# A change to a kernel

A Trainium2 kernel in raw Bass. Each change is traced through the code before it is run; then its result is given, and at the end why.

## The inputs

From the reference program:

~~~python
D_MODEL = 1024
BATCH = 1
SEQ = 256
DEPTH = 2
CHUNK = 64
RET_HEADS = 4
RET_QK_DIM = D_MODEL // RET_HEADS
RET_V_WIDTH = 2 * D_MODEL
RET_V_DIM = RET_V_WIDTH // RET_HEADS
CONV_WIDTH = D_MODEL
CONV_KERNEL = 31
N_BRANCHES = 2
IN_COLS = 2 * D_MODEL + 2 * RET_V_WIDTH + 2 * CONV_WIDTH + N_BRANCHES * D_MODEL
SPLITS = (
    D_MODEL,
    2 * D_MODEL,
    2 * D_MODEL + RET_V_WIDTH,
    2 * D_MODEL + 2 * RET_V_WIDTH,
    2 * D_MODEL + 2 * RET_V_WIDTH + CONV_WIDTH,
    2 * D_MODEL + 2 * RET_V_WIDTH + 2 * CONV_WIDTH,
)
D_FF = 2816
N_EXPERTS = 8
TOP_K = 2
EXPERT_D_FF = 1408
N_DENSE = (DEPTH + 1) // 2
N_MOE = DEPTH // 2
ROPE_BASE = 10000.0
EPS = 1e-6
kernel_name = "hybrid_retention_conformer_moe_trunk"
_drawn_inputs = setup_inputs
def setup_inputs(seed: int = 0) -> dict:
    key = jax.random.key(seed)
    ks = jax.random.split(key, 24)
    f32 = jnp.float32
    D = D_MODEL
    def nrm(k, shape, fan_in):
        return jax.random.normal(k, shape, f32) * (fan_in ** -0.5)
    def gain(k, shape):
        return 1.0 + 0.01 * jax.random.normal(k, shape, f32)
    def small(k, shape):
        return 0.01 * jax.random.normal(k, shape, f32)
    return {
        "x": jax.random.normal(ks[0], (BATCH, SEQ, D), f32),
        "mix_norm": gain(ks[1], (DEPTH, D)),
        "w_in": nrm(ks[2], (DEPTH, D, IN_COLS), D),
        "b_gate": small(ks[3], (DEPTH, N_BRANCHES * D)),
        "conv_w": nrm(ks[4], (DEPTH, CONV_KERNEL, CONV_WIDTH), CONV_KERNEL),
        "conv_b": small(ks[5], (DEPTH, CONV_WIDTH)),
        "conv_ln_g": gain(ks[6], (DEPTH, CONV_WIDTH)),
        "conv_ln_b": small(ks[7], (DEPTH, CONV_WIDTH)),
        "w_ret_o": nrm(ks[8], (DEPTH, RET_V_WIDTH, D), RET_V_WIDTH),
        "w_conv_o": nrm(ks[9], (DEPTH, CONV_WIDTH, D), CONV_WIDTH),
        "b_conv_o": small(ks[10], (DEPTH, D)),
        "w_out": nrm(ks[11], (DEPTH, D, D), D),
        "ffn_norm": gain(ks[12], (DEPTH, D)),
        "dense_w1": nrm(ks[13], (N_DENSE, D, D_FF), D),
        "dense_w3": nrm(ks[14], (N_DENSE, D, D_FF), D),
        "dense_w2": nrm(ks[15], (N_DENSE, D_FF, D), D_FF),
        "moe_router": nrm(ks[16], (N_MOE, D, N_EXPERTS), D),
        "moe_w1": nrm(ks[17], (N_MOE, N_EXPERTS, D, EXPERT_D_FF), D),
        "moe_w3": nrm(ks[18], (N_MOE, N_EXPERTS, D, EXPERT_D_FF), D),
        "moe_w2": nrm(ks[19], (N_MOE, N_EXPERTS, EXPERT_D_FF, D), EXPERT_D_FF),
        "final_norm": gain(ks[20], (D,)),
    }
def setup_inputs(seed=0):
    import zlib
    import numpy as np
    out = dict(_drawn_inputs(seed))
    spreads = {}
    factors = {'mix_norm': 2.778,
     'b_gate': 8.0,
     'conv_b': 3.845,
     'conv_ln_g': 16.241,
     'conv_ln_b': 16.316,
     'final_norm': 34.851,
     'b_conv_o': 6.692,
     'ffn_norm': 6.305}
    for name, (base, spread) in spreads.items():
        noise = np.random.default_rng([zlib.crc32(name.encode()), seed]).standard_normal(out[name].shape)
        drawn = base * np.exp(spread * noise) if base else spread * noise
        out[name] = __import__('jax').numpy.asarray(drawn.astype(out[name].dtype))
    for name, factor in factors.items():
        out[name] = (out[name] * factor).astype(out[name].dtype)
    return out
~~~

## The kernel

This version passes the check below. Parts that the changes do not touch are left out, as marked.

~~~python
from contextlib import ExitStack
import numpy as np
import concourse.bass as bass
from concourse import mybir
P = 128
D = 1024
T = 256
DEPTH = 2
KC = D // P
TT = T // P
HEADS = 4
QKD = D // HEADS
VW = 2 * D
VD = VW // HEADS
VC = VW // P
CHUNK = 64
TAPS = 31
PAD = TAPS - 1
DFF = 2816
NEXP = 8
EFF = 1408
EPS = 1e-6
UNIT = 8 * P
RING = 4
MG_TAPS = (5, 3, 4, 4, 4, 4, 3, 4, 3, 1, 1, 1, 1, 1, 1, 1)
RO_TAPS = (1, 2, 2, 3)
LN_MEAN, LN_CENTER, LN_VAR = 3, 5, 9
N_GLU, N_QK, N_V, N_G, N_MG, N_RO, N_CO, N_WO = 16, 16, 16, 16, 16, 16, 8, 8
GLU0 = 0
QK0 = GLU0 + N_GLU
V0 = QK0 + N_QK
G0 = V0 + N_V
MG0 = G0 + N_G
RO0 = MG0 + N_MG
TAIL0 = RO0 + N_RO
TAIL = [("co", 0), ("co", 1), ("co", 2)] + [u for c in range(N_CO - 3) for u in (("wo", c), ("co", c + 3))] + \
    [("wo", 5), ("wo", 6), ("wo", 7)]
MIXER_UNITS = TAIL0 + N_CO + N_WO
DENSE_CHUNKS = DFF // P
LAYER0 = (0, MIXER_UNITS + 3 * DENSE_CHUNKS)
UNITS = LAYER0[1] + MIXER_UNITS
STAGE_END = (MIXER_UNITS, LAYER0[1], UNITS)
ITEMS_MOST = NEXP + (2 * T) // (P + 1)
GROUPS = (3, 3, 3, 2)
assert sum(GROUPS) * P == EFF
BLOCKS = (("w1", 0), ("w3", 0), ("w1", 1), ("w3", 1), ("w2", 0), ("w1", 2), ("w3", 2), ("w2", 1),
          ("w1", 3), ("w3", 3), ("w2", 2), ("w2", 3))
NB = len(BLOCKS)
TURN_AFTER = (2, 4, 7, 10)
BIG = max(GROUPS) * D
LAST = min(GROUPS) * D
BIG_OF = {b: i for i, b in enumerate(b for b in BLOCKS if b[1] < 3)}
LAST_OF = {b: i for i, b in enumerate(b for b in BLOCKS if b[1] == 3)}
CHOSE_AT = 12
BRAW, BSPLIT = 4, 3
F32 = mybir.dt.float32
F32R = mybir.dt.float32r
U32 = mybir.dt.uint32
ALU = mybir.AluOpType
ACT = mybir.ActivationFunctionType
SCW = T + P
C_IDENT = 0
C_VEC = C_IDENT + P
VECS = ("mix", "convb", "lng", "lnb", "bga", "bgb", "bco", "ffn")
C_FIN = C_VEC + DEPTH * len(VECS) * KC
C_SM = C_FIN + KC
C_LATER = C_SM + 3 + NEXP
C_ONES = C_LATER
C_CW = C_ONES + P
C_ROUT = C_CW + DEPTH * KC * TAPS
C_TRI = C_ROUT + KC * NEXP
C_IOTA = C_TRI + P
C_COS = C_IOTA + P
C_SIN = C_COS + 2 * T
C_DEC = C_SIN + 2 * T
C_END = C_DEC + HEADS * SCW
def build(nc, xt, wts, big, last_group, consts, out):
    with ExitStack() as ctx:
        def sem(name):
            return ctx.enter_context(nc.semaphore(name))
        base = [nc.sbuf_base + (-nc.sbuf_base) % 64]
        places = {}
        def sb(name, shape, dt=F32, over=None, skip=0):
            size = 4 * int(np.prod(shape[1:]))
            if over is None:
                at = base[0]
                base[0] += size + (-size) % 64
                places[name] = (at, size)
            else:
                at, room = places[over]
                at += skip
                assert skip + size <= room, name
            return nc.alloc_sbuf_tensor_at(name, shape, dt, offset=at)
        x = sb("x", [P, KC, T])
        hnh = sb("hnh", [P, KC, T], F32R)
        hnl = sb("hnl", [P, KC, T], F32R)
        raw = sb("raw", [P, RING, UNIT])
        whi = sb("whi", [P, RING, UNIT], F32R)
        wlo = sb("wlo", [P, RING, UNIT], F32R)
        prob = sb("prob", [P, HEADS, SCW])
        rsq = sb("rsq", [P, 2, 4, T])
        q = sb("q", [P, HEADS, 2 * T])
        k = sb("k", [P, HEADS, 2 * T])
        v = sb("v", [P, HEADS, TT, VD])
        rh = sb("rh", [P, VC, T], F32R)
        g = sb("g", [P, VC, T])
        mga = sb("mga", [P, KC, T])
        mgb = sb("mgb", [P, KC, T])
        up = sb("up", [P, KC, PAD + T])
        cv = sb("cv", [P, KC, T])
        con = sb("con", [P, C_END])
        mtmp = sb("mtmp", [P, 2, T])
        itl_room = sb("itl_room", [P, 2, 3, P])
        small = sb("small", [P, 256])
        uh = sb("uh", [P, KC, T], F32R, over="q")
        ul = sb("ul", [P, KC, T], F32R, over="k")
        rl = sb("rl", [P, VC, T], F32R, over="v")
# ... lines 118 to 134 left out
        def across(first, size):
            places[first + "+"] = (places[first][0], size)
            return first + "+"
# ... lines 138 to 156 left out
        pa = [ctx.enter_context(nc.psum_tensor(f"pa{i}", [P, 512], F32)) for i in range(4)]
        pb = [ctx.enter_context(nc.psum_tensor(f"pb{i}", [P, 512], F32)) for i in range(4)]
# ... lines 159 to 163 left out
        before = con[:, C_TRI:C_TRI + P]
# ... lines 165 to 169 left out
        def vec(l, what, c):
            at = C_VEC + (l * len(VECS) + VECS.index(what)) * KC + c
            return con[:, at:at + 1]
        def tap(l, c, t):
            at = C_CW + (l * KC + c) * TAPS + t
            return con[:, at:at + 1]
# ... lines 176 to 178 left out
        hi_done, lo_done, unit_done = sem("hi_done"), sem("lo_done"), sem("unit_done")
# ... lines 180 to 198 left out
        lact, uh_done, ul_done = sem("lact"), sem("uh_done"), sem("ul_done")
        gated_done, mstep, mh_done, ml_done = sem("gated_done"), sem("mstep"), sem("mh_done"), sem("ml_done")
        fs_done, f32_done, fh_done, fl_done = sem("fs_done"), sem("f32_done"), sem("fh_done"), sem("fl_done")
        blanded = [sem(f"blanded{i}") for i in range(BRAW)]
# ... lines 203 to 210 left out
        FF = DENSE_CHUNKS
        H1, H3, Y = pa[0], pa[1], pa[2:4]
        SCAT = (pb[0], pb[1], pb[2], Y[0])
        UP_AT = [BLOCKS.index(("w1", i)) for i in range(4)]
        def block_source(e, j):
            b = BLOCKS[j]
            if b[1] < 3:
                return big[e, BIG_OF[b]], BIG
            return last_group[e, LAST_OF[b]], LAST
        def cols(j):
            return GROUPS[BLOCKS[j][1]] * D
        def n_items(eng):
            eng.wait_ge(plan_done, 1)
            return eng.value_load(plan[0:1, 0:1], min_val=NEXP, max_val=ITEMS_MOST)
# ... lines 225 to 229 left out
            def load(u, slot):
                sp.dma_start(raw[:, slot, :], wts[u]).then_inc(landed[slot], 16)
# ... lines 232 to 243 left out
            def load_item(i, e):
                for j in range(NB):
                    sp.wait_ge(lo_done, i * NB + (UNITS + j - BRAW + 1))
                    src, w = block_source(e, j)
                    sp.dma_start(braw[:, j % BRAW, 0:w], src).then_inc(blanded[j % BRAW], 16)
# ... lines 249 to 263 left out
        def _(pool):
            nc.gpsimd.memset(up[:, :, 0:PAD], 0.0).then_inc(pad_zero, 1)
            pool.wait_ge(lact, KC)
            nc.gpsimd.memset(up[:, :, 0:PAD], 0.0).then_inc(pad_zero, 1)
        @block.scalar
        def _(act):
            def split_hi(u):
                if isinstance(u, int) and u >= UNITS:
                    return
                act.wait_ge(landed[u % RING], 16 * (u // RING + 1))
                if u >= RING:
                    act.wait_ge(unit_done, u - RING + 1)
                nc.scalar.copy(whi[:, u % RING, :], raw[:, u % RING, :]).then_inc(hi_done, 1)
            def norm(n):
                if n:
                    nc.scalar.activation(small[:, 0:1], eps, ACT.Sqrt)
                for c in range(4):
                    if n == 0:
                        act.wait_ge(x_in[c], 16)
                    else:
                        act.wait_ge(x_done, 4 * (n - 1) + c + 1)
                    nc.scalar.activation(xsq[:, 2 * c:2 * c + 2, :], x[:, 2 * c:2 * c + 2, :],
# ... lines 286 to 304 left out
            def mixer(l):
                U = LAYER0[l]
                def first_tap(c):
                    if l == 0 and c == 0:
                        act.wait_ge(con2_in, 16)
                    act.wait_ge(u_done, 8 * l + c + 1)
                    nc.scalar.activation(cv[:, c, :], up[:, c, 0:T], ACT.Identity, bias=vec(l, "convb", c),
                                         scale=tap(l, c, 0)).then_inc(tap0, 1)
# ... lines 313 to 332 left out
                def squares(h):
                    act.wait_ge(pv_done, 4 * l + h + 1)
                    if 4 * l + h >= 2:
                        act.wait_ge(rstat_done, 4 * l + h - 1)
                    for b in range(2):
                        nc.scalar.activation(rsq[:, h % 2, 2 * b:2 * b + 2, :], pb[b][:, :],
                                             ACT.Square).then_inc(rsq_done, 1)
# ... lines 340 to 346 left out
                def ret_hi(h):
                    act.wait_ge(rn_done, 4 * l + h + 1)
                    nc.scalar.copy(rh[:, 4 * h:4 * h + 4, :], g[:, 4 * h:4 * h + 4, :]).then_inc(rh_done, 1)
# ... lines 350 to 363 left out
                for j in range(N_RO):
                    split_hi(U + RO0 + j + 4)
                    if j == LN_CENTER:
                        for c in range(4):
                            act.wait_ge(lcen, 8 * l + 2 * c + 2)
                            nc.scalar.activation(lnsq[:, 2 * c:2 * c + 2, :], cv[:, 2 * c:2 * c + 2, :],
                                                 ACT.Square).then_inc(lsq, 1)
                    if j == LN_VAR:
                        act.wait_ge(lstat, l + 1)
                        nc.scalar.activation(root[:, :], pb[3][:, 0:T], ACT.Sqrt, bias=eps).then_inc(lrms, 1)
                    if LN_VAR < j <= LN_VAR + 4:
                        c = j - LN_VAR - 1
                        for cc in (2 * c, 2 * c + 1):
                            act.wait_ge(lnrm, 8 * l + cc + 1)
# ... lines 378 to 387 left out
            def ffn():
                U, F = MIXER_UNITS, DENSE_CHUNKS
# ... lines 390 to 402 left out
            def split_block(i, j):
                act.wait_ge(blanded[j % BRAW], i * (16 * NB // BRAW) + 16 * (j // BRAW + 1))
                act.wait_ge(unit_done, i * NB + (UNITS + j - BSPLIT + 1))
                w = cols(j % NB)
                nc.scalar.copy(bhi[:, j % BSPLIT, 0:w], braw[:, j % BRAW, 0:w]).then_inc(hi_done, 1)
            def tokens():
                for b in range(4):
                    act.wait_ge(tok_tr, b + 1)
                    nc.scalar.copy(hth[:, b // 2, (b % 2) * 512:(b % 2) * 512 + 512], pa[b][:, :]).then_inc(tokh_done, 1)
            def rows(i):
                act.wait_ge(gath_done, i + 1)
                nc.scalar.copy(slot_gate, pb[2][:, 0:1])
                for b in range(2):
                    nc.scalar.copy(xgh[:, 4 * b:4 * b + 4, :], pb[b][:, :]).then_inc(xgh_done, 1)
            def outputs(i):
                act.wait_ge(unit_done, i * NB + UNITS)
                for b in range(2):
                    nc.scalar.copy(ysh[:, b * 512:(b + 1) * 512], Y[b][:, :]).then_inc(yh_done, 1)
# ... lines 421 to 443 left out
                            act.wait_ge(trh_done, i * 4 + (gr + 1))
                            nc.scalar.copy(ith[:, gr % 2, 0:w, :], pb[3][:, 0:w * P]).then_inc(fh_done, 1)
                        if j == NB - 1:
                            outputs(i + 1)
                        split_block(i, j + BSPLIT)
                        if j == 10:
                            rows(i + 1)
                        if j == 1:
                            act.wait_ge(str_done, i + 1)
                            nc.scalar.copy(selt[:, :], pb[3][:, 0:T]).then_inc(st_done, 1)
            norm(0)
            mixer(0)
            norm(1)
            ffn()
            norm(2)
            mixer(1)
            norm(3)
            moe()
            norm(4)
        @block.vector
        def _(dve):
            def split_lo(u):
                if u >= UNITS:
                    return
                dve.wait_ge(hi_done, u + 1)
                if u >= RING:
                    dve.wait_ge(unit_done, u - RING + 1)
                nc.vector.tensor_tensor(wlo[:, u % RING, :], raw[:, u % RING, :],
                                        whi[:, u % RING, :].bitcast(F32), ALU.subtract).then_inc(lo_done, 1)
            def conv_ops(l, first, last):
                taps = TAPS - 1
                for n in range(first, min(last, KC * taps)):
                    c, t = 2 * (n // (2 * taps)) + n % 2, (n % (2 * taps)) // 2 + 1
                    if t == 1:
                        dve.wait_ge(tap0, KC * l + c + 1)
                    else:
                        dve.wait_ge(conv, l * KC * taps + n - 1)
                    nc.vector.scalar_tensor_tensor(out=cv[:, c, :], in0=up[:, c, t:t + T], scalar=tap(l, c, t),
                                                   in1=cv[:, c, :], op0=ALU.mult, op1=ALU.add).then_inc(conv, 1)
            def square_sum(n, c):
                dve.wait_ge(sq_done, 4 * n + c + 1)
                nc.vector.tensor_tensor(xsum[:, c, :], xsq[:, 2 * c, :], xsq[:, 2 * c + 1, :],
                                        ALU.add).then_inc(sum_done, 1)
            def add_outputs(k, units):
                for p in range(4):
                    if p >= 2:
                        square_sum(k + 1, p - 2)
                    if p < 3:
                        dve.wait_ge(acc_done, 3 * k + p + 1)
                    else:
                        dve.wait_ge(unit_done, units)
                    xx = x[:, 2 * p:2 * p + 2, :]
                    nc.vector.tensor_tensor(xx, pb[p][:, :].rearrange("p (c t) -> p c t", c=2), xx,
                                            ALU.add).then_inc(x_done, 1)
            def norm(n):
                for c in range(4):
                    if n == 0 or n == 4 or c >= 2:
                        square_sum(n, c)
                dve.wait_ge(rms_done, n + 1)
                nc.vector.reciprocal(small[:, 4:4 + TT], small[:, 2:2 + TT]).then_inc(inv_done, 1)
                if n <= len(STAGE_END):
                    split_lo(STAGE_END[n - 1] + 3 if n else 0)
                dve.wait_ge(bc_done, n + 1)
                last = n == 2 * DEPTH
                for c in range(KC):
                    gain = con[:, C_FIN + c:C_FIN + c + 1] if last else vec(n // 2, ("mix", "ffn")[n % 2], c)
                    nc.vector.scalar_tensor_tensor(out=(yout if last else hn32)[:, c, :], in0=x[:, c, :], scalar=gain,
                                                   in1=pa[3][:, 0:T], op0=ALU.mult, op1=ALU.mult).then_inc(
                                                       fin_done if last and c % 2 else n32_done, 1)
                if n >= 2 * DEPTH - 1:
                    return
                for c in range(4):
                    dve.wait_ge(nh_done, 8 * n + 2 * c + 2)
                    nc.vector.tensor_tensor(hnl[:, 2 * c:2 * c + 2, :], hn32[:, 2 * c:2 * c + 2, :],
                                            hnh[:, 2 * c:2 * c + 2, :].bitcast(F32), ALU.subtract).then_inc(nl_done, 1)
                if n == 0:
                    for u in range(1, 4):
                        split_lo(u)
            def mixer(l):
                U = LAYER0[l]
                for p in range(8):
                    if l == 0 and p == 2:
                        dve.wait_ge(con2_in, 16)
                    split_lo(U + GLU0 + 2 * p + 4)
                    dve.wait_ge(sig_done, 8 * l + p + 1)
                    if p == 0:
                        dve.wait_ge(pad_zero, l + 1)
                    nc.vector.tensor_tensor(up[:, p, PAD:], pa[p % 4][:, 0:T], sig[:, p % 2, :],
                                            ALU.mult).then_inc(u_done, 1)
                    split_lo(U + GLU0 + 2 * p + 5)
                    conv_ops(l, 6 * max(0, p - 2), 6 * max(0, p - 1))
                done = 36
                for p in range(8):
                    dst, h = (q, p) if p < 4 else (k, p - 4)
                    split_lo(U + QK0 + 2 * p + 4)
                    dve.wait_ge(unit_done, U + QK0 + 2 * p + 2)
                    if p >= 2 or l:
                        dve.wait_ge(qk_done, 2 * (8 * l + p - 1))
                    nc.vector.tensor_tensor(rot[:, p % 2, 0, :], pa[p % 4][:, :], cos2, ALU.mult).then_inc(rot_step, 1)
                    nc.vector.tensor_tensor(rot[:, p % 2, 1, :], pa[p % 4][:, :], sin2, ALU.mult).then_inc(rot_step, 1)
                    conv_ops(l, done, done + 2)
                    split_lo(U + QK0 + 2 * p + 5)
                    dve.wait_ge(rot_step, 2 * (8 * l + p + 1))
                    nc.vector.tensor_tensor(dst[:, h, 0:T], rot[:, p % 2, 0, 0:T], rot[:, p % 2, 1, T:],
                                            ALU.subtract).then_inc(qk_done, 1)
                    nc.vector.tensor_tensor(dst[:, h, T:], rot[:, p % 2, 1, 0:T], rot[:, p % 2, 0, T:],
                                            ALU.add).then_inc(qk_done, 1)
                    done += 2
                for j in range(N_V):
                    split_lo(U + V0 + j + 4)
                    conv_ops(l, done, done + 4 - (j % 4 == 3))
                    done += 4 - (j % 4 == 3)
                conv_ops(l, done, done + 8)
                done += 8
                for h in range(HEADS):
                    dve.wait_ge(score_done, 4 * l + h + 1)
                    nc.vector.tensor_tensor(prob[:, h, :], pb[h][:, 0:SCW], con[:, C_DEC + h * SCW:C_DEC + (h + 1) * SCW],
                                            ALU.mult).then_inc(prob_done, 1)
                def gate_r(h):
                    dve.wait_ge(pv_done, 4 * l + h + 1)
                    dve.wait_ge(g_done, 8 * l + 2 * h + 2)
                    for b in range(2):
                        c = 4 * h + 2 * b
                        dve.wait_ge(rsq_done, 8 * l + 2 * h + b + 1)
                        nc.vector.tensor_tensor(g[:, c:c + 2, :], pb[b][:, :].rearrange("p (c t) -> p c t", c=2),
                                                g[:, c:c + 2, :], ALU.mult).then_inc(rg_done, 1)
                    nc.vector.tensor_tensor(rsq[:, h % 2, 0:2, :], rsq[:, h % 2, 0:2, :], rsq[:, h % 2, 2:4, :],
                                            ALU.add).then_inc(rsum_done, 1)
                for p in range(8):
                    split_lo(U + G0 + 2 * p + 4)
                    conv_ops(l, done, done + 5)
                    done += 5
                    split_lo(U + G0 + 2 * p + 5)
                    conv_ops(l, done, done + 4)
                    done += 4
                    if p in (2, 4, 6):
                        gate_r((p - 2) // 2)
                def ret_norm(h):
                    dve.wait_ge(rbc_done, 4 * l + h + 1)
                    bc = pb[h // 2][:, (h % 2) * T:(h % 2) * T + T]
                    nc.vector.tensor_tensor(g[:, 4 * h:4 * h + 4, :], g[:, 4 * h:4 * h + 4, :],
                                            bc.rearrange("p (o t) -> p o t", o=1).broadcast_to([P, 4, T]),
                                            ALU.mult).then_inc(rn_done, 1)
                def ret_lo(h):
                    dve.wait_ge(rh_done, 4 * l + h + 1)
                    nc.vector.tensor_tensor(rl[:, 4 * h:4 * h + 4, :], g[:, 4 * h:4 * h + 4, :],
                                            rh[:, 4 * h:4 * h + 4, :].bitcast(F32), ALU.subtract).then_inc(rl_done, 1)
                for j in range(N_MG):
                    split_lo(U + MG0 + j + 4)
                    if j == 1:
                        gate_r(3)
                    if j == 6:
                        dve.wait_ge(rrms_done, l + 1)
                        nc.vector.reciprocal(small[:, 16:24], small[:, 8:16]).then_inc(rinv_done, 1)
                    if j in (9, 10, 12, 14):
                        ret_norm((9, 10, 12, 14).index(j))
                    if j in (11, 13, 15):
                        ret_lo((j - 11) // 2)
                    conv_ops(l, done, done + MG_TAPS[j])
                    done += MG_TAPS[j]
                def halves(src, done):
                    nc.vector.tensor_tensor(lsum[:, :, :], src[:, 0:4, :], src[:, 4:8, :], ALU.add).then_inc(done, 1)
                    dve.wait_ge(done, 2 * l + 1)
                    nc.vector.tensor_tensor(lsum[:, 0:2, :], lsum[:, 0:2, :], lsum[:, 2:4, :], ALU.add).then_inc(done, 1)
                for j in range(N_RO):
                    c = 2 * (j // 4) + j % 2
                    if j % 4 >= 2:
                        dve.wait_ge(unit_done, U + RO0 + j + 1)
                        if j == 2:
                            dve.wait_ge(mg_done, 8 * l + 8)
                        nc.vector.tensor_tensor(gated[:, c, :], pa[c % 4][:, 0:T],
                                                mga[:, c, :], ALU.mult).then_inc(gated_done, 1)
                    split_lo(U + RO0 + j + 4)
                    if j == 0:
                        ret_lo(3)
                    if j <= LN_MEAN:
                        last = KC * (TAPS - 1) if j == LN_MEAN else done + RO_TAPS[j]
                        conv_ops(l, done, last)
                        done = last
                    if j == LN_MEAN:
                        dve.wait_ge(conv, (l + 1) * KC * (TAPS - 1))
                        halves(cv, lsum1)
                    if j == LN_CENTER:
                        dve.wait_ge(lmean, l + 1)
                        for c in range(KC):
                            nc.vector.tensor_tensor(cv[:, c, :], cv[:, c, :], pb[2][:, 0:T], ALU.subtract).then_inc(lcen, 1)
                    if j == LN_CENTER + 1:
                        dve.wait_ge(lsq, 4 * l + 4)
                        halves(lnsq, lsum2)
                    if j == LN_VAR:
                        dve.wait_ge(lrms, l + 1)
                        nc.vector.reciprocal(inv[:, :], root[:, :]).then_inc(linv, 1)
                        dve.wait_ge(linv, l + 1)
                        for c in range(KC):
                            nc.vector.tensor_tensor(cv[:, c, :], cv[:, c, :], inv[:, :], ALU.mult).then_inc(lnrm, 1)
                    if LN_VAR + 1 < j <= LN_VAR + 5:
                        c = j - LN_VAR - 2
                        dve.wait_ge(uh_done, 4 * l + c + 1)
                        nc.vector.tensor_tensor(ul[:, 2 * c:2 * c + 2, :], cv[:, 2 * c:2 * c + 2, :],
                                                uh[:, 2 * c:2 * c + 2, :].bitcast(F32), ALU.subtract).then_inc(ul_done, 1)
                for n, (what, c) in enumerate(TAIL):
                    if what == "co":
                        m = 3 * (8 * l + c)
                        dve.wait_ge(unit_done, U + TAIL0 + n + 1)
                        nc.vector.scalar_tensor_tensor(out=mtmp[:, c % 2, :], in0=pa[c % 4][:, 0:T],
                                                       scalar=vec(l, "bco", c), in1=mgb[:, c, :], op0=ALU.add,
                                                       op1=ALU.mult).then_inc(mstep, 1)
                        dve.wait_ge(ul_done, 4 * l + 4)
                        dve.wait_ge(mstep, m + 1)
                        nc.vector.tensor_tensor(cv[:, c, :], mtmp[:, c % 2, :], gated[:, c, :], ALU.add).then_inc(mstep, 2)
                    if n < len(TAIL) - 1:
                        split_lo(U + TAIL0 + n + 4)
                    if what == "co":
                        dve.wait_ge(mh_done, 8 * l + c + 1)
                        nc.vector.tensor_tensor(ml[:, c, :], cv[:, c, :], mh[:, c, :].bitcast(F32),
                                                ALU.subtract).then_inc(ml_done, 1)
                add_outputs(2 * l, U + MIXER_UNITS)
            def ffn():
                U, F = MIXER_UNITS, DENSE_CHUNKS
                for f in range(F):
                    split_lo(U + 3 * f + 3 + (f == 0))
                    dve.wait_ge(fs_done, f + 1)
                    nc.vector.tensor_tensor(f32_[:, f % 2, :], fs[:, f % 2, :], pa[f % 4][:, T:2 * T],
                                            ALU.mult).then_inc(f32_done, 1)
                    if f:
# ... lines 669 to 674 left out
            def split_block(i, j):
                dve.wait_ge(hi_done, i * NB + (UNITS + j + 1))
                w = cols(j % NB)
                nc.vector.tensor_tensor(blo[:, j % BSPLIT, 0:w], braw[:, j % BRAW, 0:w],
                                        bhi[:, j % BSPLIT, 0:w].bitcast(F32), ALU.subtract).then_inc(lo_done, 1)
            def tokens():
                for b in range(4):
                    dve.wait_ge(tokh_done, b + 1)
                    at = slice((b % 2) * 512, (b % 2) * 512 + 512)
                    nc.vector.tensor_tensor(htl[:, b // 2, at], pa[b][:, :], hth[:, b // 2, at].bitcast(F32),
                                            ALU.subtract).then_inc(tokl_done, 1)
            def route():
                lg, mx, ix = small[:, 48:64], small[:, 84:100], small[:, 100:116].bitcast(U32)
                step = [0]
                def then(ins, wait=False):
                    ins.then_inc(top, 1)
                    step[0] += 1
                    if wait:
                        dve.wait_ge(top, step[0])
# ... lines 694 to 696 left out
                for t in range(TT):
                    then(nc.vector.max(mx[:, 8 * t:8 * t + 8], lg[:, 8 * t:8 * t + 8]), t == TT - 1)
                m = mx.rearrange("p (t e) -> p t e", t=TT)
                then(nc.vector.tensor_tensor(small[:, 76:78].rearrange("p (t o) -> p t o", o=1), m[:, :, 1:2],
# ... lines 701 to 743 left out
                pick(0)
                then(nc.vector.tensor_tensor_scan(rank, over, over, 0.0, ALU.add, ALU.max), True)
                pf = small[:, 240:244]
                then(nc.vector.tensor_scalar(pf[:, 0:1], rank[:, 7:8], float(NEXP), None, ALU.add))
# ... lines 748 to 761 left out
            def pick(i):
                for t in range(TT):
                    where = slot_of[:, i, t:t + 1] if isinstance(i, int) else \
                        slot_of[:, bass.ds(i, 1), t:t + 1].rearrange("p i t -> p (i t)")
                    nc.vector.tensor_scalar(sel[:, t, :], slot_no, where, None, ALU.is_equal).then_inc(chosen, 1)
            def rows(i):
                for b in range(2):
                    dve.wait_ge(xgh_done, i * 2 + (b + 1))
                    nc.vector.tensor_tensor(xgl[:, 4 * b:4 * b + 4, :], pb[b][:, :].rearrange("p (c s) -> p c s", c=4),
                                            xgh[:, 4 * b:4 * b + 4, :].bitcast(F32), ALU.subtract).then_inc(xgl_done, 1)
            def outputs(i):
                for b in range(2):
                    dve.wait_ge(yh_done, i * 2 + (b + 1))
                    at = slice(b * 512, (b + 1) * 512)
                    nc.vector.tensor_tensor(ysl[:, at], Y[b][:, :], ysh[:, at].bitcast(F32),
                                            ALU.subtract).then_inc(yl_done, 1)
            def accumulate(i, done):
                for p in range(4):
                    dve.wait_ge(scat_done, i * 4 + (p + 1))
                    xx = x[:, 2 * p:2 * p + 2, :]
                    nc.vector.tensor_tensor(xx, SCAT[p][:, :].rearrange("p (c t) -> p c t", c=2), xx,
                                            ALU.add).then_inc(done, 1)
            def moe():
                split_block(0, 0)
# ... lines 786 to 831 left out
        def _(pe):
            mm = nc.tensor.matmul
            def tiles(u, dst, xh, xl, first, last):
                s = u % RING
                pe.wait_ge(hi_done, u + 1)
                for i in range(8):
                    w = whi[:, s, i * P:(i + 1) * P]
                    mm(dst(i), w, xh(i), start=first(i), stop=False, skip_group_check=True)
                    mm(dst(i), w, xl(i), start=False, stop=False, skip_group_check=True)
                pe.wait_ge(lo_done, u + 1)
                for i in range(8):
                    ins = mm(dst(i), wlo[:, s, i * P:(i + 1) * P], xh(i), start=False, stop=last(i),
                             skip_group_check=True)
                ins.then_inc(unit_done, 1)
# ... lines 846 to 862 left out
            def into_all(u, ah, al, first, last):
                def dst(i):
                    return pb[i // 2][:, (i % 2) * T:(i % 2) * T + T]
# ... lines 866 to 872 left out
                for p in range(4):
                    for i in (2 * p, 2 * p + 1):
# ... lines 875 to 877 left out
                        ins = mm(dst(i), wlo[:, s, at], ah, start=False, stop=True, skip_group_check=True)
                    ins.then_inc(acc_done if p < 3 else unit_done, 1)
            def project(u, dst, ah, al, k0=0, first=True, last=True):
                tiles(u, lambda i: dst, lambda i: ah[:, k0 + i, :], lambda i: al[:, k0 + i, :],
                      first=lambda i: first and i == 0, last=lambda i: last and i == 7)
            def mean(dst, done):
                for c in range(2):
                    ins = mm(dst, mean_of, lsum[:, c, :], start=c == 0, stop=c == 1)
                ins.then_inc(done, 1)
            def spread(dst, per_token, done):
                for t in range(TT):
                    ins = mm(dst[:, t * P:(t + 1) * P], per_token[:, t:t + 1].broadcast_to([P, P]), ident,
                             start=True, stop=True)
                ins.then_inc(done, 1)
            def norm(n):
                if n == 0:
                    pe.wait_ge(con_in, 16)
                for c in range(4):
                    pe.wait_ge(sum_done, 4 * n + c + 1)
                    for t in range(TT):
                        ins = mm(pa[0][:, t:t + 1], xsum[:, c, t * P:(t + 1) * P], inv_d, start=c == 0 and t == 0,
                                 stop=c == 3, skip_group_check=True)
                ins.then_inc(stat_done, 1)
                pe.wait_ge(inv_done, n + 1)
                spread(pa[3][:, 0:T], small[:, 4:4 + TT], bc_done)
            def mixer(l):
                U = LAYER0[l]
                def half(j):
                    return pa[(j // 2) % 4][:, (j % 2) * T:(j % 2) * T + T]
                opening(U + GLU0, 2 * l, half)
                for j in range(4, N_GLU):
                    project(U + GLU0 + j, half(j), hnh, hnl)
                for j in range(N_QK):
                    project(U + QK0 + j, half(j), hnh, hnl)
                for cg in range(4):
                    for j in range(4):
                        u = U + V0 + 4 * cg + j
                        s = u % RING
                        pe.wait_ge(hi_done, u + 1)
                        for part in range(2):
                            if part:
                                pe.wait_ge(lo_done, u + 1)
                            for kk in range(2):
                                w = (wlo if part else whi)[:, s, kk * 512:(kk + 1) * 512]
                                for t in range(TT):
                                    dst = pa[(2 * cg + t) % 4][:, :]
                                    for a in ((hnh,) if part else (hnh, hnl)):
                                        ins = mm(dst, a[:, 2 * j + kk, t * P:(t + 1) * P], w,
                                                 start=j == 0 and kk == 0 and part == 0 and a is hnh,
                                                 stop=j == 3 and part == 1 and kk == 1, skip_group_check=True)
                        ins.then_inc(unit_done, 1)
                pe.wait_ge(qk_done, 16 * l + 16)
                for h in range(HEADS):
                    for t in range(TT):
                        n0, dst = t * P, pb[h][:, 0:T] if t == 0 else pb[h][:, T:SCW]
                        for c in range(2):
                            ins = mm(dst, k[:, h, c * T + t * P:c * T + (t + 1) * P], q[:, h, c * T + n0:(c + 1) * T],
                                     start=c == 0, stop=c == 1)
                    ins.then_inc(score_done, 1)
                def pv(h):
                    pe.wait_ge(prob_done, 4 * l + 4)
                    pe.wait_ge(v_done, 2 * (4 * l + h + 1))
                    if h:
                        pe.wait_ge(rg_done, 8 * l + 2 * h)
                        pe.wait_ge(rsq_done, 8 * l + 2 * h)
                    for e in range(4):
                        dst = pb[e // 2]
                        o = (e % 2) * T
                        mm(dst[:, o:o + T], v[:, h, 0, e * P:(e + 1) * P], prob[:, h, 0:T], start=True, stop=True)
                        ins = mm(dst[:, o + P:o + T], v[:, h, 1, e * P:(e + 1) * P], prob[:, h, T:SCW], start=False,
                                 stop=True, skip_group_check=True)
                    ins.then_inc(pv_done, 1)
                def rstat(h):
                    pe.wait_ge(rsum_done, 4 * l + h + 1)
                    for t in range(TT):
                        for c in range(2):
                            ins = mm(pb[2][:, 8 + 2 * h + t:9 + 2 * h + t], rsq[:, h % 2, c, t * P:(t + 1) * P], inv_v,
                                     start=c == 0, stop=c == 1)
                    ins.then_inc(rstat_done, 1)
                for p in range(8):
                    project(U + G0 + 2 * p, half(2 * p), hnh, hnl)
                    project(U + G0 + 2 * p + 1, half(2 * p + 1), hnh, hnl)
                    if p % 2:
                        pv(p // 2)
                    if p in (4, 6):
                        rstat((p - 4) // 2)
                for p in range(8):
                    project(U + MG0 + 2 * p, half(2 * p), hnh, hnl)
                    if p == 4:
                        pe.wait_ge(rg_done, 8 * l + 8)
                        pe.wait_ge(rsq_done, 8 * l + 8)
                        pe.wait_ge(rinv_done, l + 1)
                        for h in range(HEADS):
                            spread(pb[h // 2][:, (h % 2) * T:(h % 2) * T + T], small[:, 16 + 2 * h:18 + 2 * h], rbc_done)
                    project(U + MG0 + 2 * p + 1, half(2 * p + 1), hnh, hnl)
                    if p < 2:
                        rstat(2 + p)
                for j in range(N_RO):
                    c, part = 2 * (j // 4) + j % 2, (j % 4) // 2
                    if j in (0, 2):
                        pe.wait_ge(rh_done, 4 * l + 2 + j)
                        pe.wait_ge(rl_done, 4 * l + 2 + j)
                    project(U + RO0 + j, pa[c % 4][:, 0:T], rh, rl, k0=8 * part, first=part == 0, last=part == 1)
                    if j == LN_MEAN + 1:
                        pe.wait_ge(lsum1, 2 * l + 2)
                        mean(pb[2][:, 0:T], lmean)
                    if j == LN_VAR:
                        pe.wait_ge(lsum2, 2 * l + 2)
                        mean(pb[3][:, 0:T], lstat)
                pe.wait_ge(uh_done, 4 * l + 4)
                pe.wait_ge(ul_done, 4 * l + 4)
                for n, (what, c) in enumerate(TAIL):
                    u = U + TAIL0 + n
                    if what == "co":
                        if c >= 4:
                            pe.wait_ge(mstep, 3 * (8 * l + c - 4) + 1)
                        project(u, pa[c % 4][:, 0:T], uh, ul)
                    else:
                        pe.wait_ge(mh_done, 8 * l + c + 1)
                        pe.wait_ge(ml_done, 8 * l + c + 1)
                        into_all(u, mh[:, c, :], ml[:, c, :], first=c == 0, last=c == N_WO - 1)
            def ffn():
                U, F = MIXER_UNITS, DENSE_CHUNKS
                def down(f, u):
                    pe.wait_ge(fh_done, f + 1)
                    pe.wait_ge(fl_done, f + 1)
                    into_all(u, fhh[:, f % 4, :], fhl[:, f % 4, :], first=f == 0, last=f == F - 1)
                opening(U, 1, lambda j: pa[j // 2][:, (j % 2) * T:(j % 2) * T + T])
                for f in range(F + 1):
                    if 1 < f < F:
                        u = U + 3 * f - 1
                        project(u, pa[f % 4][:, 0:T], hnh, hnl)
                        project(u + 1, pa[f % 4][:, T:2 * T], hnh, hnl)
                    if f:
                        down(f - 1, U + 3 * f + 1 - (f == F) * 2)
            def route():
                for t in range(TT):
                    for c in range(KC):
                        if t == 0:
                            pe.wait_ge(n32_done, 8 * 3 + c + 1)
                        ins = mm(pb[2][:, 48 + 8 * t:56 + 8 * t], hn32[:, c, t * P:(t + 1) * P],
                                 con[:, C_ROUT + c * NEXP:C_ROUT + (c + 1) * NEXP], start=c == 0, stop=c == KC - 1)
                ins.then_inc(logit_done, 1)
                pe.wait_ge(x_done, 12)
                for b in range(4):
                    for i in range(4):
                        c = 4 * (b % 2) + i
                        ins = nc.tensor.transpose(pa[b][:, i * P:(i + 1) * P], hn32[:, c, (b // 2) * P:(b // 2 + 1) * P], ident)
                    ins.then_inc(tok_tr, 1)
                pe.wait_ge(top, CHOSE_AT)
                chose = small[:, 216:232]
                at = [pb[2][:, 64 + 8 * i:72 + 8 * i] for i in range(3)]
                mm(at[0], before, chose[:, 0:8], start=True, stop=True)
                mm(at[1], ones, chose[:, 0:8], start=True, stop=False)
                mm(at[1], before, chose[:, 8:16], start=False, stop=True)
                mm(at[2], ones, chose[:, 0:8], start=True, stop=False)
                mm(at[2], ones, chose[:, 8:16], start=False, stop=True).then_inc(pos_done, 1)
            def gather(i):
                for c in range(KC):
                    dst = pb[c // 4][:, (c % 4) * P:(c % 4 + 1) * P]
                    for t in range(TT):
                        mm(dst, hth[:, t, c * P:(c + 1) * P], sel[:, t, :], start=t == 0, stop=False)
                        mm(dst, htl[:, t, c * P:(c + 1) * P], sel[:, t, :], start=False, stop=t == TT - 1)
                for t in range(TT):
                    gate = gate_of[:, i, t:t + 1] if isinstance(i, int) else \
                        gate_of[:, bass.ds(i, 1), t:t + 1].rearrange("p i t -> p (i t)")
                    ins = mm(pb[2][:, 0:1], sel[:, t, :].bitcast(F32), gate, start=t == 0, stop=t == TT - 1)
                ins.then_inc(gath_done, 1)
            def scatter(i):
                pe.wait_ge(yh_done, i * 2 + 2)
                pe.wait_ge(yl_done, i * 2 + 2)
                pe.wait_ge(st_done, i + 1)
                for p in range(4):
                    for c in (2 * p, 2 * p + 1):
                        dst = SCAT[p][:, (c % 2) * T:(c % 2) * T + T]
                        mm(dst, ysh[:, c * P:(c + 1) * P], selt[:, :], start=True, stop=False)
                        ins = mm(dst, ysl[:, c * P:(c + 1) * P], selt[:, :], start=False, stop=True)
                    ins.then_inc(scat_done, 1)
            def block_up(i, j):
                s, w = j % BSPLIT, GROUPS[BLOCKS[j][1]] * P
                dst = (H1 if BLOCKS[j][0] == "w1" else H3)[:, 0:w]
                pe.wait_ge(hi_done, i * NB + (UNITS + j + 1))
                for c in range(KC):
                    mm(dst, xgh[:, c, :], bhi[:, s, c * w:(c + 1) * w], start=c == 0, stop=False)
                    mm(dst, xgl[:, c, :], bhi[:, s, c * w:(c + 1) * w], start=False, stop=False)
                pe.wait_ge(lo_done, i * NB + (UNITS + j + 1))
                for c in range(KC):
                    ins = mm(dst, xgh[:, c, :], blo[:, s, c * w:(c + 1) * w], start=False, stop=c == KC - 1)
                ins.then_inc(unit_done, 1)
            def block_down(i, j):
                s, gr = j % BSPLIT, BLOCKS[j][1]
                pe.wait_ge(fh_done, i * 4 + (FF + gr + 1))
                pe.wait_ge(fl_done, i * 4 + (FF + gr + 1))
                if gr == 0:
                    pe.wait_ge(x_acc, i * 4 + 4)
                pe.wait_ge(hi_done, i * NB + (UNITS + j + 1))
                for part in range(2):
                    if part:
                        pe.wait_ge(lo_done, i * NB + (UNITS + j + 1))
                    for c in range(GROUPS[gr]):
                        for b in range(2):
                            w = (blo if part else bhi)[:, s, c * D + b * 512:c * D + (b + 1) * 512]
                            for a in ((ith,) if part else (ith, itl)):
                                ins = mm(Y[b][:, :], a[:, gr % 2, c, :], w, start=gr == 0 and c == 0 and a is ith and not part,
                                         stop=gr == 3 and part == 1 and c == GROUPS[gr] - 1, skip_group_check=True)
                ins.then_inc(unit_done, 1)
            def turn(i, gr):
                pe.wait_ge(f32_done, i * 4 + (FF + gr + 1))
                pe.wait_ge(fl_done, i * 4 + (FF + gr))
                if gr == 0:
                    pe.wait_ge(st_done, i + 2)
                for c in range(GROUPS[gr]):
                    ins = nc.tensor.transpose(pb[3][:, c * P:(c + 1) * P], inner[:, c * P:(c + 1) * P], ident)
                ins.then_inc(trh_done, 1)
            def moe():
# ... lines 1093 to 1098 left out
                with pe.Fori(0, n, 1) as i:
                    for j in range(NB):
# ... lines 1101 to 1111 left out
                        if BLOCKS[j][0] == "w3":
                            if j > 1:
                                pe.wait_ge(f32_done, i * 4 + (FF + BLOCKS[j][1]))
                        (block_down if BLOCKS[j][0] == "w2" else block_up)(i, j)
                        if j == 1:
                            scatter(i)
# ... lines 1118 to 1132 left out
def columns(w):
    kk, n = w.shape
    w = w.reshape(kk // D, KC, P, n // P, P)
    return w.transpose(3, 0, 2, 1, 4).reshape(-1, P, UNIT)
def wide(w):
    w = w.reshape(4, 2, P, w.shape[1] // 512, 512)
    return w.transpose(3, 0, 2, 1, 4).reshape(-1, P, UNIT)
def kernel(**inputs):
# ... lines 1141 to 1143 left out
    def pairs(u, w):
        return np.stack([u, w], 1).reshape(-1, P, UNIT)
    wts = np.empty((UNITS, P, UNIT), np.float32)
    for l in range(DEPTH):
        U = LAYER0[l]
# ... lines 1149 to 1168 left out
    for b in BLOCKS:
        n0, w = sum(GROUPS[:b[1]]) * P, GROUPS[b[1]] * P
        m = a["moe_" + b[0]][0]
        if b[0] == "w2":
            m = m[:, n0:n0 + w].reshape(NEXP, w // P, P, D)
        else:
            m = m[:, :, n0:n0 + w].reshape(NEXP, KC, P, w)
        m = m.transpose(0, 2, 1, 3).reshape(NEXP, P, -1)
        if b[1] < 3:
            big[:, BIG_OF[b]] = m
        else:
            last_group[:, LAST_OF[b]] = m
    con = np.zeros((P, C_END), np.float32)
# ... lines 1182 to 1184 left out
    con[:, C_COS:C_COS + 2 * T] = np.tile(np.cos(ang), 2)
    con[:, C_SIN:C_SIN + 2 * T] = np.tile(np.sin(ang), 2)
# ... lines 1187 to 1214 left out
    args = [nc.dram_tensor(n, v.shape, F32, kind="ExternalInput").ap() for n, v in feeds.items()]
    args.append(nc.dram_tensor("out", (P, KC, T), F32, kind="ExternalOutput").ap())
# ... lines 1217 to 1220 left out
~~~

## The check

Each version is built for the chip and then run in the instruction-level simulator with its race detector on. The run must end, and the outputs must be finite and agree with the reference within bounds. A version can fail by a data race, a semaphore race, a deadlock, NaN or inf, wrong values, a read of memory that it has not written, or a refusal by the build. The simulator fills memory that was never written with NaN and refuses most reads of bytes that still belong to an earlier tile.

## Change 1, to the kernel above

~~~diff
--- before.py
+++ after.py
@@ -22,9 +22,14 @@
 EPS = 1e-6
 UNIT = 8 * P
 RING = 4
-MG_TAPS = (5, 3, 4, 4, 4, 4, 3, 4, 3, 1, 1, 1, 1, 1, 1, 1)
-RO_TAPS = (1, 2, 2, 3)
-LN_MEAN, LN_CENTER, LN_VAR = 3, 5, 9
+GLU_TAPS = (0, 0, 6, 6, 6, 6, 6, 6)
+QK_TAPS = 2
+V_TAPS = (4, 4, 4, 4)
+SCORE_TAPS = 8
+G_TAPS = (5, 4)
+MG_TAPS = (5, 4, 5, 4, 4, 4, 4, 4, 4, 1, 1, 1, 1, 1, 1, 1)
+RO_TAPS = (1, 3, 3, 3)
+LN_MEAN, LN_CENTER, LN_VAR = 2, 4, 8
 N_GLU, N_QK, N_V, N_G, N_MG, N_RO, N_CO, N_WO = 16, 16, 16, 16, 16, 16, 8, 8
 GLU0 = 0
 QK0 = GLU0 + N_GLU
@@ -531,8 +536,8 @@
                     nc.vector.tensor_tensor(up[:, p, PAD:], pa[p % 4][:, 0:T], sig[:, p % 2, :],
                                             ALU.mult).then_inc(u_done, 1)
                     split_lo(U + GLU0 + 2 * p + 5)
-                    conv_ops(l, 6 * max(0, p - 2), 6 * max(0, p - 1))
-                done = 36
+                    done = sum(GLU_TAPS[0:p + 1])
+                    conv_ops(l, done - GLU_TAPS[p], done)
                 for p in range(8):
                     dst, h = (q, p) if p < 4 else (k, p - 4)
                     split_lo(U + QK0 + 2 * p + 4)
@@ -541,20 +546,20 @@
                         dve.wait_ge(qk_done, 2 * (8 * l + p - 1))
                     nc.vector.tensor_tensor(rot[:, p % 2, 0, :], pa[p % 4][:, :], cos2, ALU.mult).then_inc(rot_step, 1)
                     nc.vector.tensor_tensor(rot[:, p % 2, 1, :], pa[p % 4][:, :], sin2, ALU.mult).then_inc(rot_step, 1)
-                    conv_ops(l, done, done + 2)
+                    conv_ops(l, done, done + QK_TAPS)
                     split_lo(U + QK0 + 2 * p + 5)
                     dve.wait_ge(rot_step, 2 * (8 * l + p + 1))
                     nc.vector.tensor_tensor(dst[:, h, 0:T], rot[:, p % 2, 0, 0:T], rot[:, p % 2, 1, T:],
                                             ALU.subtract).then_inc(qk_done, 1)
                     nc.vector.tensor_tensor(dst[:, h, T:], rot[:, p % 2, 1, 0:T], rot[:, p % 2, 0, T:],
                                             ALU.add).then_inc(qk_done, 1)
-                    done += 2
+                    done += QK_TAPS
                 for j in range(N_V):
                     split_lo(U + V0 + j + 4)
-                    conv_ops(l, done, done + 4 - (j % 4 == 3))
-                    done += 4 - (j % 4 == 3)
-                conv_ops(l, done, done + 8)
-                done += 8
+                    conv_ops(l, done, done + V_TAPS[j % 4])
+                    done += V_TAPS[j % 4]
+                conv_ops(l, done, done + SCORE_TAPS)
+                done += SCORE_TAPS
                 for h in range(HEADS):
                     dve.wait_ge(score_done, 4 * l + h + 1)
                     nc.vector.tensor_tensor(prob[:, h, :], pb[h][:, 0:SCW], con[:, C_DEC + h * SCW:C_DEC + (h + 1) * SCW],
@@ -571,11 +576,11 @@
                                             ALU.add).then_inc(rsum_done, 1)
                 for p in range(8):
                     split_lo(U + G0 + 2 * p + 4)
-                    conv_ops(l, done, done + 5)
-                    done += 5
+                    conv_ops(l, done, done + G_TAPS[0])
+                    done += G_TAPS[0]
                     split_lo(U + G0 + 2 * p + 5)
-                    conv_ops(l, done, done + 4)
-                    done += 4
+                    conv_ops(l, done, done + G_TAPS[1])
+                    done += G_TAPS[1]
                     if p in (2, 4, 6):
                         gate_r((p - 2) // 2)
                 def ret_norm(h):
@@ -991,6 +996,8 @@
                     if what == "co":
                         if c >= 4:
                             pe.wait_ge(mstep, 3 * (8 * l + c - 4) + 1)
+                        else:
+                            pe.wait_ge(gated_done, 8 * l + c + 5)
                         project(u, pa[c % 4][:, 0:T], uh, ul)
                     else:
                         pe.wait_ge(mh_done, 8 * l + c + 1)
~~~

### Trace

**Step 1. The diff, in order.**
- Constants: the new tables GLU_TAPS, QK_TAPS, V_TAPS, SCORE_TAPS and G_TAPS; new MG_TAPS and RO_TAPS; LN_MEAN, LN_CENTER, LN_VAR go from 3, 5, 9 to 2, 4, 8. The LN constants move `halves`, the centring, `lnsq`, `root`, `inv`, `uh`, `ul`, and the PE means into pb[2] and pb[3]; semaphores lsum1, lmean, lcen, lsq, lsum2, lstat, lrms, linv, lnrm, lact, uh_done, ul_done.
- GLU loop: the `conv_ops` ranges come from a prefix sum (cv, up, conv, tap0).
- QK, V, score: the same ranges from tables; V has one more tap in each group of four.
- G loop: 5 and 4 by name.
- PE tail: for co with c < 4, a new wait `gated_done >= 8 * l + c + 5` before pa[c % 4] is written.

**Step 2. Does the tap schedule still issue ops 0..239 once each?**
- GLU: p=0 and p=1 give (0,0); p=2 gives 0..6; p=3 gives 6..12; p=7 gives 30..36. The old formula gives the same ranges, and `done` is 36 after the loop.
- QK: 8*2 gives 52. V: 16 groups of 4 give 116 (was 112). Score: 124. G: 8*9 gives 196.
- MG: 5+4+5+4+4+4+4+4+4 = 38, so 234 after j=8, and seven ones give 241. That is one above 240.
- `range(first, min(last, KC * taps))` clips. MG j=14 issues op 239 and j=15 has range(240, 240), which is empty.
- RO: j=0 has first=241 and j=1 has first=242, both empty ranges. At j=2 `last` is 240 with first=245, also empty.
- Then `dve.wait_ge(conv, (l + 1) * KC * (TAPS - 1))` waits for 240, or 480 in layer 1, and exactly that many increments exist. No op is lost or doubled.

**Step 3. Ordering between taps.**
- Op n with t > 1 waits for conv >= 240*l + n-1, so n-1 ops of this layer are done, op n-2 among them. That is the previous tap on the same c. Example: n=62 has c=2, t=2 and waits for 61, which covers op 60.
- This rule depends on n alone, not on the stage that issues it.
- Ops with t == 1 are n=0, 1, 60, 61, 120, 121, 180, 181, and they wait on tap0.

**Step 4. Can an earlier first-tap wait deadlock?**
- n=60 opens V j=2 in both versions (52+8).
- n=120 used to come at G p=0 and now falls in the score range 116..124, before the prob multiplies. It waits for tap0 >= 8l+5. n=180 moves from the second slot of G p=6 (179..183) to the first (178..183).
- Apart from con2_in at l == 0 and c == 0, `first_tap(c)` needs only u_done 8l+c+1, from the GLU loop of the same DVE queue. Its call sites are in the left-out part of the ACT mixer.
- Even if ACT called it as late as the start of G, PE would not hold ACT up. The scores need qk_done only, G0..G0+3 have their lo halves from V j=12..15, and PE first needs prob_done in pv(0), after four G units. No cycle shows in the printed lines.

**Step 5. Mean at LN_MEAN=2.**
- DVE j=2: gated c=0 (unit_done U+RO0+3, mg_done), split_lo(RO0+6), wait conv, then `halves(cv, lsum1)`.
- PE runs unit 3, waits for lsum1 >= 2l+2 and writes pb[2]. Unit 3 needs lo from MG j=15, and DVE j=2 needs only unit 2, so neither side waits on the other.
- The earlier content of pb[2] is rstat in columns 8..15. The inverse of that data fed `small[:, 16:24]` and the spreads, and PE waited for rinv_done, so those statistics were consumed. The spreads use pb[0] and pb[1].
- lsum is placed in the left-out lines 118 to 134. If it lies over `up`, the conv wait covers it. If over rsq, rstat(3) was issued after MG unit 3, whereas DVE at RO j=2 has waited for a later unit_done, and PE matmuls complete in program order.

**Step 6. Centring and squares at 4, variance at 5.**
- DVE j=4 splits unit 8, waits for lmean (PE, after unit 3), then subtracts pb[2] eight times. PE does not touch pb[2] until the first wo, so the bank has one user.
- ACT j=4 does split_hi(RO0+8) first, so DVE's hi_done wait is met. It then waits for lcen 2, 4, 6, 8 (+8l) and squares.
- DVE j=5 needs hi_done from ACT j=5, which follows the squares; those need only lcen. `halves(lnsq, lsum2)` waits for lsq 4l+4. It overwrites lsum, whose reader was the mean, and lmean was waited for at j=4.

**Step 7. LN_VAR=8.**
- PE: after unit 8 it waits for lsum2 >= 2l+2 (DVE j=5) and writes pb[3].
- ACT j=8: split_hi(12) needs unit 8, then lstat, then the Sqrt, lrms. DVE j=8: split_lo(12), then lrms, reciprocal, linv wait, eight multiplies.
- PE unit 9 needs its lo from DVE j=5. Nothing closes a circle.
- ACT writes uh at j=9..12 after lnrm (part of that body is left out). DVE writes ul at j=10..13 after uh_done 1..4 (+4l). The old readers of q and k are the score matmuls, finished many units before. All indices stay below N_RO=16.

**Step 8. What does the earlier ul_done uncover?**
- The last ul now issues at DVE j=13, but gated c=6 and 7 read pa[2] and pa[3] at j=14 and 15. PE's tail starts on ul_done 4l+4. Could co 2 start writing pa[2] while gated 6 still reads it?
- `tiles` issues the whi matmuls before its lo_done wait, so the lo half of TAIL0+2 (DVE j=14) would come too late. co 1's lo wait reaches only j=13. That would be a bank conflict by itself.
- The added wait is 8l+c+5. The gated multiplies increment once each in order c=0..7, so c+5 means gated c+4 has finished, and (c+4) % 4 = c, the bank about to be written.
- For c=0 it is 5 (j=10, pa[0]); c=1, 6 (j=11); c=2, 7 (j=14); c=3, 8 (j=15, pa[3]). In layer 1 these are 13..16 and the total reaches 16. The increment sits on the reader itself, so it marks completion.
- co with c >= 4 waits for mstep from the earlier co on that bank, as before.

**Step 9. Does the new wait hang?**
- gated 7 needs unit_done U+RO0+16, PE's last RO unit, issued before the tail. DVE j=10..15 waits only on RO units, hi halves and uh_done.
- ACT's split_hi up to TAIL0+3 needs RO units only. co 3 is at tail n=4, when gated 7 is already before DVE's tail loop in program order. All waits can be met.

**Step 10. Later users.**
- The tail overwrite of cv waits for ul_done 4l+4, and each ul waited for uh_done, so the uh copy and the ul subtraction have both read cv.
- Reuse of pa by RO units: unit 8 on pa[0] follows unit 7's lo wait (DVE j=3), past gated 0 and 1. Unit 12 on pa[2] follows unit 11's lo wait (DVE j=7), past gated 2 and 3. LN stages at 4 and 8 do not disturb this.
- Pool's second pad memset waits for lact >= 8; lact follows lnrm, so the LN scratch has been read by then.
- No operand shape, dtype or allocation changes.

**Step 11. Weighing.**
No fault was found. The riskiest access is co 2's hi matmul into pa[2] beside gated 6's read, closed by `pe.wait_ge(gated_done, 8 * l + c + 5)`. The tap sum of 241 is closed by `min(last, KC * taps)`. What remains is the left-out placement of the LN scratch and of `first_tap`. The forecast is that the version passes.

Verdict before the run: it passes the check (chance of passing: 93 in 100).

### Result

The version passed the check.

## Why change 1 passed

A near version failed with a data race:

~~~text
PsumBankConflict: PSUM bank conflict (core 0): PE WRITE(pa2) and the earlier DVE READ(pa2) both use PSUM bank 2, partitions 0-31, and nothing orders them: the earlier instruction is DVE instruction #452 and engine PE is only synchronized with DVE instructions through #451.
Prior Instruction I-3020 : DVE TensorTensor wait:S[unit_done]>=95 out=[dt.float32@gated_75_set+1536:[[2048, 128], [1, 256]]] in=[dt.float32@pa2_set:[[512, 128], [1, 256]], dt.float32@mga_62_set+1536:[[2048, 128], [1, 256]]] op=AluOpType.mult  update:S[gated_done]++1
[cut]
~~~

From that version to this one (the hunks that bear on the fault; 4 others are left out):

~~~diff
--- before.py
+++ after.py
@@ -23,7 +23,12 @@
 UNIT = 8 * P
 RING = 4
-MG_TAPS = (5, 3, 4, 4, 4, 4, 3, 4, 3, 1, 1, 1, 1, 1, 1, 1)
-RO_TAPS = (1, 2, 2, 3)
-LN_MEAN, LN_CENTER, LN_VAR = 3, 5, 8
+GLU_TAPS = (0, 0, 6, 6, 6, 6, 6, 6)
+QK_TAPS = 2
+V_TAPS = (4, 4, 4, 4)
+SCORE_TAPS = 8
+G_TAPS = (5, 4)
+MG_TAPS = (5, 4, 5, 4, 4, 4, 4, 4, 4, 1, 1, 1, 1, 1, 1, 1)
+RO_TAPS = (1, 3, 3, 3)
+LN_MEAN, LN_CENTER, LN_VAR = 2, 4, 8
 N_GLU, N_QK, N_V, N_G, N_MG, N_RO, N_CO, N_WO = 16, 16, 16, 16, 16, 16, 8, 8
 GLU0 = 0
@@ -992,4 +997,6 @@
                         if c >= 4:
                             pe.wait_ge(mstep, 3 * (8 * l + c - 4) + 1)
+                        else:
+                            pe.wait_ge(gated_done, 8 * l + c + 5)
                         project(u, pa[c % 4][:, 0:T], uh, ul)
                     else:
~~~

The weak place is bank pa[2] at the end of the retention output. With `LN_VAR` at 8 the last `ul` subtraction is at DVE j=13, but the multiply for gated c=6 reads pa[2] at j=14. PE's tail starts on `pe.wait_ge(ul_done, 4 * l + 4)`. `tiles` then writes co 2's whi products into pa[2] before its own lo_done wait, and co 1's lo_done wait reaches only j=13. Here `pe.wait_ge(gated_done, 8 * l + c + 5)` closes it: for c=2 in layer 0 it asks for 7, which is the increment on gated 6 itself.

The near version has the same `LN_VAR` of 8 and lacks that wait. Its message prints the pair's DVE side: instruction #452, `wait:S[unit_done]>=95` (80+14+1, so j=14), reading pa2 with mga at +1536 (6*256, so c=6), and PE ordered only through #451. #451 is likely the last `ul`; the PE write is likely co 2's first matmul.

The starting kernel had `LN_VAR` 9: its last `ul` came at j=14, after gated 6, so ul_done covered the read. The conflict rule is the message's; the Trainium skill's PSUM page likewise bars two engines from one bank and quadrant at once. The chip was not run.

The trace in hindsight. The forecast was right. Step 8 decided it: it named gated 6 against co 2 on pa[2], showed why neither ul_done nor co 1's lo_done wait covers it, and closed it with the new wait. The near run confirms that danger.

The recount agrees: 36, 52, 116, 124, 196, 234, 241 clipped to 240; wait values 5 to 8, then 13 to 16.

Steps 4, 5, 7 and 10 leaned partly on left-out lines: the call sites of `first_tap`, the placement of `lsum`, the uh copy and the lact increment. The pass settles in the simulator that no deadlock or race arises from them.

To carry over. When a stage is moved earlier and its semaphore also stands in for a later read on the same queue, list what still follows its last increment and check that each such PSUM read is waited for before the bank is written again.
